# Two-layer modulated transformer block: attention, Fourier mixing, gated feed-forward, pooling

A Trainium2 kernel in Tile, and a series of changes to it. Each change is traced through the code, then its result is given.

The kernel keeps the residual `h` in SBUF as eight 128-row slabs and updates it in place through a mixer (attention plus a Fourier branch), a feed-forward layer, a pooling mixer and a second feed-forward layer. `Norm` squares the slabs on ScalarE and GpSimd, sums them over partitions with matmuls against `ones`, and turns the sum into a reciprocal root that `norm_apply` multiplies in. Weights and activations are split into a high and a low part, and `passes` accumulates three matmuls per product in PSUM. Tiles of one tag share `bufs` slots: the squares of `h` that `nx` takes, `rows` and `nrm_u` all draw on the eight `tmp` slots of `pb`. Tile derives the semaphores from the order in which the code reads and writes each tile, and a few `issue_after` blocks add ordering on one engine.

## The inputs

The reference program's inputs, by name, type and shape:

~~~text
x: float32 [1, 512, 1024]
c: float32 [1, 1024]
ctx: float32 [1, 256, 1024]
c_ctx: float32 [1024]
ada_w: float32 [2, 1024, 6144]
ada_b: float32 [2, 6144]
norm_mix_g: float32 [2, 1024]
norm_ffn_g: float32 [2, 1024]
mix_in_w: float32 [1, 1024, 1280]
mix_out_w: float32 [1, 1024, 1024]
attn_sink: float32 [1, 8]
pool_w: float32 [1, 4, 256, 256]
pool_scale: float32 [1, 1024]
ffn_w1: float32 [2, 1024, 2816]
ffn_w3: float32 [2, 1024, 2816]
ffn_w2: float32 [2, 2816, 1024]
final_g: float32 [1024]
~~~

## The kernel

This version passes the check below. Parts that the changes do not touch are left out, as marked.

~~~python
from contextlib import ExitStack
import concourse.bass as bass
import concourse.tile as tile
from concourse import mybir
from concourse.masks import make_identity
from concourse._compat import with_exitstack
F32 = mybir.dt.float32
F32R = mybir.dt.float32r
BF16 = mybir.dt.bfloat16
AF = mybir.ActivationFunctionType
ALU = mybir.AluOpType
AX = mybir.AxisListType
PSUM = bass.MemoryType.PSUM
P = 128
T = 512
L = 256
KT = 8
D = 1024
NHID = 22
GROUPS = [(0, 8), (8, 8), (16, 6)]
EPS = 1e-6
WINS = (2, 4, 8, 16)
NEG = -1e38
TC_ARGS = {}
@with_exitstack
def kernel_body(
    ctx: ExitStack,
    tc: tile.TileContext,
    xT: bass.AP,
    cond: bass.AP,
    condR: bass.AP,
    ctxT: bass.AP,
    adaP: bass.AP,
    adaR: bass.AP,
    adaB: bass.AP,
    gains: bass.AP,
    sink: bass.AP,
    wa: bass.AP,
    wf: bass.AP,
# ... lines 40 to 49 left out
):
    nc = tc.nc
    cp = ctx.enter_context(tc.tile_pool(name="cp", bufs=1))
    wp_ = ctx.enter_context(tc.tile_pool(name="wp", bufs=3))
    pb = ctx.enter_context(tc.tile_pool(name="pb", bufs=2))
    mm = ctx.enter_context(tc.tile_pool(name="mm", bufs=3, space=PSUM))
    fl = ctx.enter_context(tc.tile_pool(name="fl", bufs=1, space=PSUM))
    ss = ctx.enter_context(tc.tile_pool(name="ss", bufs=2, space=PSUM))
    def act(out, in_, func=AF.Copy, **kw):
        return nc.scalar.activation(out=out, in_=in_, func=func, **kw)
    DVE, ACT, PE = mybir.EngineType.DVE, mybir.EngineType.Activation, mybir.EngineType.PE
    def last(engine):
        return next(q for q in reversed(nc.cur_bb.bb.instructions) if q.engine == engine)
    def pinned(engine, f, *a):
        with tc.issue_after(last(engine)):
            f(*a)
    def f32(ap):
        return ap.bitcast(F32)
    def big(name):
        return pb.tile([P, 4, T], F32R, tag="b8", bufs=4, name=name)
    def pick(pool, tag):
        return pb if tag == "tmp" else pool
    cond_sb = cp.tile([P, KT, 2], F32, name="cond_sb")
    nc.sync.dma_start(out=cond_sb, in_=cond)
    h = cp.tile([P, KT, T], F32, name="h")
    for i, j in ((0, 2), (2, 4), (4, 6), (6, 8)):
        nc.sync.dma_start(out=h[:, i:j, :], in_=xT[:, i:j, :])
    adaB_sb = cp.tile([P, 2, 48], F32, name="adaB_sb")
    g_sb = cp.tile([P, 6, KT], F32, name="g_sb")
    sink_sb = cp.tile([P, 8], F32, name="sink_sb")
    ones = cp.tile([P, P], F32, name="ones")
    nc.vector.memset(ones, 1.0)
    eps = cp.tile([P, 1], F32, name="eps")
    nc.vector.memset(eps, EPS)
    ident = cp.tile([P, P], F32, name="ident")
    make_identity(nc, ident)
    identb = cp.tile([P, P], BF16, name="identb")
    nc.vector.tensor_copy(identb, ident)
    mask_f = wp_.tile([P, 2, P], F32, tag="whi", bufs=3, name="mask_f")
    nc.vector.memset(mask_f, 0.0)
    nc.gpsimd.affine_select(out=mask_f[:, 0, :], in_=mask_f[:, 0, :], pattern=[[1, P]],
                            compare_op=ALU.is_ge, fill=NEG, base=0, channel_multiplier=-1)
    nc.gpsimd.affine_select(out=mask_f[:, 1, :], in_=mask_f[:, 1, :], pattern=[[-1, P]],
                            compare_op=ALU.is_ge, fill=NEG, base=0, channel_multiplier=1)
    mask = cp.tile([P, 2, P], BF16, name="mask")
    nc.vector.tensor_copy(mask, mask_f)
    nsink = cp.tile([P, 8], F32, name="nsink")
    condB = cp.tile([P, D], F32, name="condB")
    def raw_tile(n, name):
        return wp_.tile([P, n], F32, tag="raw", bufs=4, name=name)
    alt = {"pool": None}
    class Stream:
        def __init__(self, units, LD=4, LS=2):
            self.units, self.LD, self.LS, self.raw, self.ready, self.used = units, LD, LS, [], [], 0
        def load(self, n):
            while len(self.raw) < min(n, len(self.units)):
                src, m = self.units[len(self.raw)]
                self.raw.append(raw_tile(m, "w_r"))
                nc.sync.dma_start(out=self.raw[-1], in_=src)
        def fill(self, used):
            while len(self.ready) < min(used + self.LS, len(self.units)):
                k = len(self.ready)
                self.load(k + 1)
                n = self.units[k][1]
                pool, t = (wp_, "") if alt["pool"] is None or k % 2 == 0 else (alt["pool"], "2")
                hi = pool.tile([P, n], F32R, tag="whi" + t, bufs=3, name="w_h")
                act(hi, self.raw[k])
                lo = pool.tile([P, n], F32R, tag="wlo" + t, bufs=3, name="w_l")
                nc.vector.tensor_tensor(lo, self.raw[k], f32(hi), op=ALU.subtract)
                self.ready.append((hi, lo))
            self.load(used + self.LD)
        def get(self):
            self.used += 1
            self.fill(self.used)
            return self.ready[self.used - 1]
        def peek(self, n):
            self.load(self.used + n + 1)
            return self.raw[self.used + n]
    def passes(acc, w, m, start, stop):
        (wh, wl), (mh, ml) = w, m
        nc.tensor.matmul(acc, wh, mh, start=start, stop=False)
        nc.tensor.matmul(acc, wl, mh, start=False, stop=False)
        nc.tensor.matmul(acc, wh, ml, start=False, stop=stop)
    def ada_load(src, alloc):
        units = []
        for u in range(4):
            units.append(alloc())
            nc.sync.dma_start(out=units[-1], in_=src[:, 2 * u:2 * u + 2, :].rearrange("p k c -> p (k c)"))
        return units
    def ada_cols(rows, ps2, nt, ncond):
        for t in range(nt):
            nc.tensor.transpose(ps2[:, t * P:(t + 1) * P], rows[:, t * P:(t + 1) * P], ident)
        red = cp.tile([P, nt, ncond], F32, tag=f"adared{nt}", bufs=2, name="red")
        v = ps2.rearrange("p (t g c) -> p t c g", t=nt, g=4, c=32)[:, :, 0:ncond, :]
        nc.vector.tensor_reduce(out=red, in_=v, op=ALU.add, axis=AX.X)
        return red
    ada = [cp.tile([P, 48], F32, name=f"ada{l}") for l in range(2)]
    class AdaCols:
        def __init__(self, blocks):
            self.tasks = [(l, t) for l, t0 in blocks for t in range(t0, t0 + 8)]
            self.raw, self.done = [], 0
        def load(self, n):
            while len(self.raw) < min(n, len(self.tasks)):
                l, t = self.tasks[len(self.raw)]
                self.raw.append(raw_tile(1024, "ada_r"))
                nc.sync.dma_start(out=self.raw[-1], in_=adaR[48 * l + t])
        def step(self, ahead=1):
            if self.done == len(self.tasks):
                return
            self.load(self.done + 1)
            (l, t), r = self.tasks[self.done], self.raw[self.done]
            nc.vector.scalar_tensor_tensor(out=r, in0=r, scalar=1.0, in1=condB, op0=ALU.mult, op1=ALU.mult,
                                           accum_out=ada[l][:, t:t + 1])
            self.done += 1
            if t % 8 == 7:
                c = slice(t - 7, t + 1)
                nc.vector.tensor_tensor(ada[l][:, c], ada[l][:, c], adaB_sb[:, l, c], op=ALU.add)
            self.load(self.done + ahead)
    class Norm:
        def __init__(self, pool, n, warm_at=1, sq=("tmp", 8, "tmp", 8), eng=None, direct=1, pool_at=()):
            self.pool_at = pool_at
            self.pool, self.n, self.warm_at, self.sq, self.eng = pool, n, warm_at, sq, eng
            self.nacc, self.parts = KT - direct, []
        def add(self, kt, src):
            sq, n = self.sq, self.n
            s = pick(self.pool, sq[0] if kt else sq[2]).tile([P, n], F32, tag=sq[0] if kt else sq[2], bufs=sq[1] if kt else sq[3], name="sq")
            if kt in self.pool_at:
                nc.gpsimd.tensor_tensor(s, src, src, op=ALU.mult)
            else:
                act(s, src, AF.Square)
            if kt == self.warm_at:
                warm = cp.tile([P, 1], F32, tag="warm", bufs=2, name="warm")
                act(warm, s[:, 0:1], AF.Sqrt)
            if kt == 0 or kt >= self.nacc:
                self.parts.append(s)
            else:
                (self.eng or nc.vector).tensor_tensor(self.parts[0], self.parts[0], s, op=ALU.add)
        def rstd_cols(self, ps=None):
            if ps is None:
                ps = mm.tile([P, 512], F32, tag="mm", name="nrm_ps")
            nb = self.n // P
            for m, src_ in enumerate(self.parts):
                for b in range(nb):
                    nc.tensor.matmul(ps[:, b:b + 1], src_[:, b * P:(b + 1) * P], ones[:, 0:1],
                                     start=(m == 0 and b == 0), stop=(m == len(self.parts) - 1 and b == nb - 1))
            std = cp.tile([P, nb], F32, tag="stdc", bufs=2, name="std")
            act(std, ps[:, 0:nb], AF.Sqrt, scale=1.0 / D, bias=eps)
            rs = cp.tile([P, nb], F32, tag="stdc", bufs=2, name="rs")
            nc.vector.reciprocal(out=rs, in_=std)
            return rs
        def rstd(self, evac=False, banks=None):
            n, nb = self.n, self.n // P
            R = 32 * nb
            ps = banks[0] if banks else mm.tile([P, 512], F32, tag="mm", name="nrm_ps")
            for m, src_ in enumerate(self.parts):
                for b in range(nb):
                    nc.tensor.matmul(ps[32 * b:32 * b + 32, 0:P], ones[:, 0:32], src_[:, b * P:(b + 1) * P],
                                     start=(m == 0), stop=(m == len(self.parts) - 1), tile_position=(0, 32 * b))
            self.summed = last(PE)
            std = cp.tile([P, P], F32, tag="std", bufs=2, name="std")
            act(std[:R], ps[:R, 0:P], AF.Sqrt, scale=1.0 / D, bias=eps[:R])
            rs = cp.tile([P, P], F32, tag="std", bufs=2, name="rs")
            nc.vector.reciprocal(out=rs[:R], in_=std[:R])
            bc = banks[1] if banks else mm.tile([P, 512], F32, tag="mm", name="bc_ps")
            for b in range(nb):
                nc.tensor.matmul(bc[:, b * P:(b + 1) * P], ident[:R, 32 * b:32 * b + 1].broadcast_to([R, P]),
                                 rs[:R], start=True, stop=True)
            if not evac:
                return bc[:, :n]
            rstd = self.pool.tile([P, n], F32, tag="Uh" if n == T else "gr", bufs=1, name="rstd")
            act(rstd, bc[:, :n])
            return rstd
    class Lead:
        def __init__(self, l, A, alloc, wb):
            self.l, self.A, self.alloc, self.hs = l, A, alloc, []
            self.wb = [wb[:, 0:P], wb[:, P:2 * P]]
        def shift(self, m, raw):
            for k in range(KT):
                b, r = ada[self.l][:, 24 + k:25 + k], raw[:, k * P:(k + 1) * P]
                if k == 0:
                    nc.vector.tensor_scalar_mul(self.wb[m], r, b)
                else:
                    nc.vector.scalar_tensor_tensor(out=self.wb[m], in0=r, scalar=b, in1=self.wb[m], op0=ALU.mult,
                                                   op1=ALU.add)
        def add(self, kt):
            hi, lo = self.alloc(kt, 0), self.alloc(kt, 1)
            scaled(h[:, kt, :], self.A[:, kt:kt + 1], hi, lo)
            self.hs.append((hi, lo))
        def product(self):
# ... lines 239 to 241 left out
            self.hp = ss.tile([P, 1024], F32, tag="s", name="h_ps")
# ... lines 243 to 247 left out
            ps = mm.tile([P, 512], F32, tag="mm", name="sh_ps")
            for m in range(2):
                nc.tensor.matmul(ps[:, m:m + 1], self.wb[m], ones[:, 0:1], start=True, stop=True)
            b = cp.tile([P, 2], F32, tag="lb", bufs=1, name="lb")
            act(b, ps[:, 0:2])
            self.b = b
        def result(self, rstd, sf):
            rb = sf("rb")
            act(rb, rstd)
            rstd = rb
            z1 = sf("z1")
            nc.vector.tensor_tensor(z1, self.hp[:, 0:512], rstd, op=ALU.mult)
            si = sf("si")
            act(si, z1, AF.Silu, bias=self.b[:, 0:1])
            z3 = sf("z3")
            nc.vector.tensor_tensor(z3, self.hp[:, 512:1024], rstd, op=ALU.mult)
            av = sf("av")
            nc.vector.scalar_tensor_tensor(out=av, in0=z3, scalar=self.b[:, 1:2], in1=si, op0=ALU.add, op1=ALU.mult)
            return av
    def scaled(h_, a, hi, lo):
        act(hi, h_, scale=a)
        nc.vector.scalar_tensor_tensor(out=lo, in0=h_, scalar=a, in1=f32(hi), op0=ALU.mult, op1=ALU.subtract)
    def norm_apply(pool, src, n, rstd, A, B, hi, lo, late=None):
        u = pb.tile([P, n], F32, tag="tmp", bufs=8, name="nrm_u")
        nc.vector.scalar_tensor_tensor(out=u, in0=src, scalar=A, in1=rstd, op0=ALU.mult, op1=ALU.mult)
        act(hi, u, AF.Identity, bias=B)
        if late:
            late()
        def low():
            nc.vector.scalar_tensor_tensor(out=lo, in0=u, scalar=B, in1=f32(hi), op0=ALU.add, op1=ALU.subtract)
        if late is None:
            low()
        return low
    def scale_cols(l, t0, gi, name):
        a = cp.tile([P, KT], F32, name=name)
        nc.vector.scalar_tensor_tensor(out=a, in0=ada[l][:, t0:t0 + KT], scalar=1.0, in1=g_sb[:, gi, :],
                                       op0=ALU.add, op1=ALU.mult)
        return a
    def ffn_units(l):
        u = []
        for gi, (j0, nj) in enumerate(GROUPS):
            for j in range(j0, j0 + nj):
                u += [(w1[l, j], 1024), (w3[l, j], 1024)]
            u += [(w2a[l, gi, dt] if gi < 2 else w2b[l, dt], nj * P) for dt in range(KT)]
        return u
    def wo_unit(dt, half):
        return wo[dt][:, half * 512:half * 512 + 512], 512
    ws = Stream([(wf[i], 1024) for i in range(4)] + [wo_unit(dt, half) for half in range(2) for dt in range(KT)]
                + ffn_units(0) + [(wp[0], 1024), (wp[1], 1024)] + ffn_units(1))
    with ExitStack() as es:
        pa = es.enter_context(tc.tile_pool(name="pa", bufs=1))
        pt = es.enter_context(tc.tile_pool(name="pt", bufs=2))
        def sl(name, n=512, dt=F32, tag="tmp", bufs=8):
            return pick(pt, tag).tile([P, n], dt, tag=tag, bufs=bufs, name=name)
        condS = sl("condS", n=256, tag="gr", bufs=1).rearrange("p (k c) -> p k c", k=KT)
        nc.vector.memset(condS, 0.0)
        act(condS[:, :, 0:2], cond_sb, AF.Silu)
        warm = cp.tile([P, 1], F32, tag="warm", bufs=2, name="warm")
        act(warm, condS[:, 0, 0:1], AF.Sqrt, scale=0.0)
        nx = Norm(pt, T, warm_at=None, direct=3, pool_at=(1, 4))
        for k in range(KT):
            nx.add(k, h[:, k, :])
        xn = []
        s1 = ss.tile([P, 1024], F32, tag="s", name="s_kv")
        s2 = ss.tile([P, 1024], F32, tag="s", name="s_cx")
        rstd_x = nx.rstd(evac=True)
        ctx_sb = [sl("ctx_sb", tag="ft", bufs=4) for _ in range(4)]
        ctx_v = [ctx_sb[k // 2][:, (k % 2) * L:(k % 2 + 1) * L] for k in range(KT)]
        XH, XL = [[big(n) for _ in range(2)] for n in ("XH", "XL")]
        perm_sb = pa.tile([P, P], F32, name="perm_sb")
        St = sl("St", tag="Ul", bufs=1)
        misc = s2[:, 512:1024]
        mcols, nu = [], [0]
        def unit():
            nu[0] += 1
            return raw_tile(512, "ada_q") if nu[0] % 3 == 0 else sl("ada_q", tag="q", bufs=8)
        adau = []
        def ada_rows(units, ps, n):
            for u, r in enumerate(units):
                for k in range(2):
                    kt = 2 * u + k
                    g = kt % 4
                    nc.tensor.matmul(ps[32 * g:32 * g + 32, :], condS[:, kt, :], r[:, k * n:(k + 1) * n],
                                     start=(kt < 4), stop=(kt >= 4), tile_position=(0, 32 * g))
        def mod_rows(kt):
            ada_rows(adau[kt], misc[:, 0:256], 256)
            rows = sl("rows", n=256)
            act(rows, misc[:, 0:256])
            return rows
        def mod_cols(kt, rows):
            red = ada_cols(rows, misc[:, 256:512], 2, 2)
            m = cp.tile([P, 2, 2], F32, name=f"mcol{kt}")
            b = adaB_sb[:, 0, kt:kt + 9:8]
            nc.vector.tensor_tensor(m, red, b.unsqueeze(2).broadcast_to([P, 2, 2]), op=ALU.add)
            a = cp.tile([P, 2], F32, name=f"acol{kt}")
            nc.vector.tensor_scalar(a, m[:, 1, :], 1.0, g_sb[:, 0, kt:kt + 1], op0=ALU.add, op1=ALU.mult)
            mcols.append((a, m))
        wkv = []
        war = []
        def load_kt(kt):
            raw = sl("wa_r", n=774, tag="d3", bufs=8)[:, 0:768]
            adau.append(ada_load(adaP[kt], unit))
            if kt == 0:
                nc.sync.dma_start(out=adaB_sb, in_=adaB)
                nc.sync.dma_start(out=g_sb, in_=gains)
            nc.sync.dma_start(out=raw, in_=wa[kt])
            war.append(raw)
        wsp = []
        def split_w(kt):
            raw = war[kt]
            wh = wp_.tile([P, 512], F32R, tag="whi", bufs=3, name="wa_h")
            act(wh, raw[:, 0:512])
            wl = wp_.tile([P, 512], F32R, tag="wlo", bufs=3, name="wa_l")
            nc.vector.tensor_tensor(wl, raw[:, 0:512], f32(wh), op=ALU.subtract)
            if kt % 2 == 0:
                wkv.append([sl("wkv", n=640, dt=F32R, tag="p", bufs=10) for _ in range(2)])
            kh, kl = [t[:, (kt % 2) * 256:(kt % 2) * 256 + 256] for t in wkv[-1]]
            act(kh, raw[:, 512:768])
            nc.vector.tensor_tensor(kl, raw[:, 512:768], f32(kh), op=ALU.subtract)
            wsp.append((wh, wl, kh, kl))
        def prep_x(kt):
            a, m = mcols[kt]
            xh, xl = XH[kt // 4][:, kt % 4, :], XL[kt // 4][:, kt % 4, :]
            norm_apply(pt, h[:, kt, :], T, rstd_x, a[:, 0:1], m[:, 0, 0:1], xh, xl)
            xn.append((xh, xl))
        def project_x(kt, tiles):
            wh, wl, kh, kl = wsp[kt]
            for j in tiles:
                if j < 2:
                    w = (kh[:, j * P:(j + 1) * P], kl[:, j * P:(j + 1) * P])
                else:
                    w = (wh[:, (j - 2) * P:(j - 1) * P], wl[:, (j - 2) * P:(j - 1) * P])
                passes(accs[j], w, xn[kt], kt == 0, kt == KT - 1)
        cn = []
        def prep_ctx(kt):
            a, m = mcols[kt]
            c = sl("cn", dt=F32R, tag="gf"[kt % 2], bufs=(2, 4)[kt % 2])
            ch, cl = c[:, 0:L], c[:, L:2 * L]
            norm_apply(pt, ctx_v[kt], L, rstd_c, a[:, 1:2], m[:, 0, 1:2], ch, cl)
            cn.append((ch, cl))
        def project_ctx(kt):
            for j in range(2):
                c0 = (kt % 2) * 256 + j * P
                w = [t[:, c0:c0 + P] for t in wkv[kt // 2]]
                passes(s2[:, j * L:(j + 1) * L], w, cn[kt], kt == 0 and j == 0, kt == KT - 1 and j == 1)
        dh, dl = [], []
        def dft_constants():
            for c0, n in ((0, 772), (772, 774)):
                dr = raw_tile(n, "dft_r")
                nc.sync.dma_start(out=dr, in_=dft[:, c0:c0 + n])
                a = sl("dh", n=774, dt=F32R, tag="d3", bufs=8)
                act(a[:, :n], dr)
                b = sl("dl", n=774, dt=F32R, tag="d3", bufs=8)
                nc.vector.tensor_tensor(b[:, :n], dr, f32(a[:, :n]), op=ALU.subtract)
                dh.append(a)
                dl.append(b)
        acol = AdaCols([(0, 16), (0, 24), (0, 32)])
        for kt in range(3):
            load_kt(kt)
        r0 = last(ACT)
        with tc.issue_after(nx.summed):
            rows = mod_rows(0)
        mod_cols(0, rows)
        a0 = last(DVE)
        prep_x(0)
        with tc.issue_after(a0), tc.issue_after(r0):
            split_w(0)
        split_w(1)
        accs = [s1[:, 0:512], s1[:, 512:1024]]
        accs += [mm.tile([P, 512], F32, tag="mm", name=f"q_ps{j}") for j in range(3)]
        accs.append(fl.tile([P, 512], F32, tag="fl", name="q_ps3"))
        rows = mod_rows(1)
        for kt in range(KT):
            if kt + 3 < KT:
                load_kt(kt + 3)
            project_x(kt, (0,))
            if kt + 1 < KT:
                mod_cols(kt + 1, rows)
                prep_x(kt + 1)
            project_x(kt, (1, 2, 3))
            if kt + 2 < KT:
                rows = mod_rows(kt + 2)
                split_w(kt + 2)
            if kt == 3:
                for i in range(4):
                    nc.sync.dma_start(out=ctx_sb[i], in_=ctxT[:, 2 * i:2 * i + 2, :].rearrange("p k t -> p (k t)"))
                nc.sync.dma_start(out=sink_sb, in_=sink)
                nc.vector.tensor_scalar_mul(nsink, sink_sb, -1.0)
                nc.sync.dma_start(out=perm_sb, in_=rope[:, 0:P])
                nc.sync.dma_start(out=St, in_=rope[:, P + 512:P + 1024])
                nc.sync.dma_start(out=condB, in_=condR)
                act(condB, condB, AF.Silu)
            if kt == 5:
                ncx = Norm(pt, L, sq=("g", 2, "f", 4))
                for k in range(KT):
                    ncx.add(k, ctx_v[k])
            project_x(kt, (4, 5))
            if kt == 6:
                Ct = sl("Ct", tag="Uh", bufs=1)
                nc.sync.dma_start(out=Ct, in_=rope[:, P:P + 512])
                rstd_c = ncx.rstd(evac=True, banks=(misc[:, 0:128], misc[:, 256:512]))
                for k in range(3):
                    prep_ctx(k)
                dft_constants()
                ws.fill(0)
        KH = [sl(f"KH{i}", n=774, dt=F32R, tag="d3", bufs=8) for i in range(2)]
        KL = [sl(f"KL{i}", n=774, dt=F32R, tag="d3", bufs=8) for i in range(2)]
        QS = [sl(f"QS{i}", dt=F32R, tag="q", bufs=8) for i in range(8)]
        VS = pa.tile([P, 6, 2, 64], F32, name="VS")
        def take(src, sw):
            r0 = sl("r_0", n=640, tag="p", bufs=10)[:, 0:512]
            act(r0, src)
            return r0, sw
        def swap(r0, sw):
            nc.tensor.matmul(sw, perm_sb, r0, start=True, stop=True)
            t1 = sl("r_t1")
            nc.gpsimd.tensor_tensor(t1, r0, Ct, op=ALU.mult)
            return t1, sw
        def rot(t1, sw):
            t2 = sl("r_t2")
            nc.vector.tensor_tensor(t2, sw, St, op=ALU.mult)
            r = sl("r_r")
            nc.vector.tensor_tensor(r, t1, t2, op=ALU.add)
            return r
        def split_k(src, c0, n):
            for kv in range(2):
                a, b = slice(64 * kv, 64 * kv + 64), slice(64 - 64 * kv, 128 - 64 * kv)
                act(KH[kv][a, c0:c0 + n], src[a, :])
                nc.vector.tensor_tensor(KL[kv][a, c0:c0 + n], src[a, :], f32(KH[kv][a, c0:c0 + n]), op=ALU.subtract)
                act(KH[kv][b, c0:c0 + n], src[a, :])
                act(KL[kv][b, c0:c0 + n], f32(KL[kv][a, c0:c0 + n]))
        def split_q(j, r):
            for kv in range(2):
                a, b = slice(64 * kv, 64 * kv + 64), slice(64 - 64 * kv, 128 - 64 * kv)
                q = QS[4 * kv + j]
                act(q[a, :], r[a, :])
                nc.vector.tensor_tensor(q[b, :], r[a, :], f32(q[a, :]), op=ALU.subtract)
        def values(c, v, vp):
            n = v.shape[-1] // P
            for b in range(n):
                nc.tensor.transpose(vp[:, b * P:(b + 1) * P], v[:, b * P:(b + 1) * P], ident)
            act(VS[:, c:c + n, :, :].rearrange("p b k d -> p (b k d)"), vp)
        qps = accs[2:]
        k0 = take(s1[:, 0:512], s1[:, 0:512])
        q3 = take(qps[3], None)
        vt = [sl("vt"), sl("vt", n=L)]
        for k in range(2):
# ... lines 495 to 497 left out
        q0 = take(qps[0], qps[0])
        act(vt[0], s1[:, 512:1024])
        for k in range(2, KT):
            if k + 3 < KT:
# ... lines 502 to 508 left out
        q2 = take(qps[2], qps[2])
        def dcon(t, c0, n, rows=P):
            return (dh[t][:rows, c0:c0 + n], dl[t][:rows, c0:c0 + n])
        CD, SD = dcon(0, 0, P), dcon(0, P, P)
        CE = [dcon(0, 256 + 258 * i, 258) for i in range(2)]
        SO = [dcon(1, 258 * i, 258) for i in range(2)]
        RW = dcon(1, 516, 258, rows=2)
        us = []
        def fourier_in(i):
            w = ws.get()
            fp = fl.tile([P, 512], F32, tag="fl", name="f_ps")
            for kt in range(KT):
                s_ = slice(kt * P, (kt + 1) * P)
                passes(fp, (w[0][:, s_], w[1][:, s_]), xn[kt], kt == 0, kt == KT - 1)
                if kt == KT - 1:
                    us.append(sl("f_sb", tag="f", bufs=4))
                    act(us[-1], fp)
                yield
        def fourier_dft(i):
            f = us[i]
            U = sl("U", n=514, tag="ft", bufs=4)
            nc.vector.memset(U[:, 257:259], 0.0)
            nc.vector.tensor_copy(U[:, 0:257:256], f[:, 0:257:256])
            nc.vector.tensor_tensor(U[:, 1:256], f[:, 1:256], f[:, 511:256:-1], op=ALU.add)
            nc.vector.tensor_tensor(U[:, 259:514], f[:, 1:256], f[:, 511:256:-1], op=ALU.subtract)
            uh = sl("Uh", n=514, dt=F32R, tag="Uh", bufs=1)
# ... lines 535 to 538 left out
            gp = fl.tile([P, 512], F32, tag="fl", name="g_ps")
# ... lines 540 to 547 left out
            ep = fl.tile([P, 512], F32, tag="fl", name="e_ps")
# ... lines 549 to 560 left out
            op = fl.tile([P, 512], F32, tag="fl", name="o_ps")
# ... lines 562 to 571 left out
        def blocks(i):
            return [b for b in (i - 1, i, i + 1) if 0 <= b < 4]
        def scores(i, jp, s_, st):
# ... lines 575 to 580 left out
            sp = ss.tile([P, 1024], F32, tag="s", name="s_ps")
            for c, (k0, n) in ((lo_, (b0 * P, nb * P)), (512, (512, 256))):
                nc.tensor.matmul(sp[:, c:c + n], q, KH[kv][:, k0:k0 + n], start=True, stop=False)
                nc.tensor.matmul(sp[:, c:c + n], q, KL[kv][:, k0:k0 + n], start=False, stop=(c == 512))
            masks = [(b, 0 if b < i else 1) for b in blocks(i) if b != i]
# ... lines 586 to 590 left out
            nc.vector.tensor_reduce(out=mx, in_=sp[:, lo_:hi_], op=ALU.max, axis=AX.X)
            nc.vector.tensor_scalar(nm[:, c1:c1 + 1], mx, -0.125, nsink[:, 4 * kv + j:4 * kv + j + 1],
                                    op0=ALU.mult, op1=ALU.min)
            p = sl("p", n=640, tag="p", bufs=10)
            act(p[:, :hi_ - lo_], sp[:, lo_:hi_], AF.Exp, scale=0.125, bias=nm[:, c1:c1 + 1],
                accum_out=sm[:, c1:c1 + 1])
            Ps[c1] = p
        def recip(jp, nm, sm):
            d4 = sl("d4", n=4, tag="d4", bufs=2)
            nc.vector.tensor_tensor(d4.rearrange("p (k j) -> p k j", k=2), nm.rearrange("p (k j) -> p k j", k=2),
                                    sink_sb.rearrange("p (k j) -> p k j", k=2)[:, :, 2 * jp:2 * jp + 2], op=ALU.add)
            e4 = sl("e4", n=4, tag="e4", bufs=2)
            act(e4, d4, AF.Exp)
            s4 = sl("s4", n=4, tag="s4", bufs=2)
            nc.vector.tensor_tensor(s4, sm, e4, op=ALU.add)
            r4 = sl("r4", n=4, tag="r4", bufs=4)
            nc.vector.reciprocal(out=r4, in_=s4)
            return r4
        def attn_out(i, jp, st):
            kbs = blocks(i) + [4, 5]
            N = len(kbs)
            nm, sm, Ps = st
            def turn(n):
                tp = mm.tile([P, 512], F32, tag="mm", name="t_ps")
                for c in range(4):
                    nc.tensor.transpose(tp[:, c * P:(c + 1) * P], Ps[c][:, n * P:(n + 1) * P], ident)
                th = sl("th")
                act(th, tp)
                return th
            ops = mm.tile([P, 512], F32, tag="mm", name="pv_ps")
            th = turn(0)
            r4 = recip(jp, nm, sm)
            for n in range(N):
                nxt = turn(n + 1) if n + 1 < N else None
                for kv in range(2):
                    nc.tensor.matmul(ops[64 * kv:64 * kv + 64, 0:256], VS[:, kbs[n], kv, :],
                                     th[:, 256 * kv:256 * kv + 256], start=(n == 0), stop=(n == N - 1),
                                     tile_position=(0, 64 * kv))
                th = nxt
                yield
            rp = mm.tile([P, 512], F32, tag="mm", name="rb_ps")
            for j in range(2):
                for kv in range(2):
                    c = 2 * kv + j
                    nc.tensor.matmul(rp[64 * kv:64 * kv + 64, j * P:(j + 1) * P],
                                     r4[:, c:c + 1].broadcast_to([P, 64]), ident, start=True, stop=True,
                                     tile_position=(0, 64 * kv))
            rb = sl("rb")[:, 0:256]
            act(rb, rp[:, 0:256])
            o = sl("o")[:, 0:256]
            nc.vector.tensor_tensor(o, ops[:, 0:256], rb, op=ALU.mult)
            ov = o.rearrange("p (j t) -> p j t", j=2)
            oh = OH[:, 2 * jp:2 * jp + 2, i * P:(i + 1) * P]
            act(oh, ov)
            nc.vector.tensor_tensor(OL[:, 2 * jp:2 * jp + 2, i * P:(i + 1) * P], ov, f32(oh), op=ALU.subtract)
            yield
        def mix_part(dt, half, mh, ml):
            w = ws.get()
            acc = (fl if half == 0 else mm).tile([P, 512], F32, tag="fl" if half == 0 else "mm", name="mo_ps")
            for k in range(4):
                s_ = slice(k * P, (k + 1) * P)
                passes(acc, (w[0][:, s_], w[1][:, s_]), (mh[:, k, :], ml[:, k, :]), k == 0, k == 3)
                if k == 3:
                    nc.vector.scalar_tensor_tensor(out=h[:, dt, :], in0=acc, scalar=ada[0][:, 16 + dt:17 + dt],
                                                   in1=h[:, dt, :], op0=ALU.mult, op1=ALU.add)
                yield
        def inputs():
            for n in range(4):
                yield from fourier_in(n)
        def dfts():
            for n in range(4):
                yield from fourier_dft(n)
        def mixes():
            for dt in range(KT):
                yield from mix_part(dt, 0, YH, YL)
        f_in, f_dft, f_mix = inputs(), dfts(), mixes()
        def run(gen, n):
            for _ in range(n):
                next(gen, None)
        def stats():
            return sl("nm", n=4, tag="nm", bufs=4), sl("sm", n=4, tag="sm", bufs=4), [None] * 4
        run(f_in, 4)
        kc = s2[:, 0:256]
        act(vt[1], s2[:, 256:512])
        split_k(kc, 512, 256)
        r = rot(*q0)
        split_q(0, r)
        q1 = swap(*q1)
        run(f_in, 4)
        vp = ss.tile([P, 1024], F32, tag="s", name="v_ps")
# ... lines 681 to 685 left out
        for s_ in range(4):
# ... lines 687 to 690 left out
            if s_ == 1:
                q3 = swap(q3[0], mm.tile([P, 512], F32, tag="mm", name="sw_ps"))
# ... lines 693 to 695 left out
        ADA, DFT, MIX = (2, 2, 2, 2, 4, 4, 4, 4), (0, 5, 5, 6, 0, 0, 0, 0), (0, 0, 0, 0, 9, 9, 8, 6)
        def fill(u, n, N):
            def due(c):
                return c[u] * (n + 1) // N - c[u] * n // N
            if u == 0:
                run(f_in, 2)
            run(f_dft, due(DFT))
            run(f_mix, due(MIX))
            for _ in range(due(ADA)):
                pinned(DVE, acol.step)
        for u, (i, jp) in enumerate(units):
            out = attn_out(i, jp, st)
            if u < 7:
                st = stats()
            for n in range(len(blocks(i)) + 2):
                if u < 7 and n < 4:
                    scores(*units[u + 1], n, st)
                next(out)
                fill(u, n, len(blocks(i)) + 2)
            if u == 0:
                run(f_in, 32)
                YH, YL, OH, OL = [big(n) for n in ("YH", "YL", "OH", "OL")]
            for _ in out:
                pass
        run(f_mix, 32)
        while acol.done < len(acol.tasks):
            acol.step()
        nrm = Norm(pt, T)
        Af = scale_cols(0, 32, 2, "Af0")
        lead = Lead(0, Af, lambda kt, m: sl("hA", n=(512, 640)[m], dt=F32R, tag="qp"[m], bufs=(8, 10)[m])[:, 0:512],
                    sl("wb", tag="g", bufs=2))
        for dt in range(KT):
            for _ in mix_part(dt, 1, OH, OL):
                pass
            nrm.add(dt, h[:, dt, :])
            lead.add(dt)
        rstd = nrm.rstd()
        lead.product()
    pf = ctx.enter_context(tc.tile_pool(name="pf", bufs=2))
    alt["pool"] = pf
    def sf(name, n=512, dt=F32, tag="tmp", bufs=8):
        return pick(pf, tag).tile([P, n], dt, tag=tag, bufs=bufs, name=name)
    acol1 = AdaCols([(0, 40)] + [(1, 8 * k) for k in range(6)])
    def ffn(l, rstd, A, lead, each=None):
        nrm = Norm(pf, T)
        hn, late = [], []
        for kt in range(KT):
            if kt % 4 == 0:
                HH, HL = big("hnh"), big("hnl")
            hh, hl = HH[:, kt % 4, :], HL[:, kt % 4, :]
            late.append(norm_apply(pf, h[:, kt, :], T, rstd, A[:, kt:kt + 1], ada[l][:, 24 + kt:25 + kt], hh, hl,
                                   late[-1] if late else (lambda: None)))
            hn.append((hh, hl))
        late[-1]()
        for gi, (j0, nj) in enumerate(GROUPS):
            a = []
            for j in range(j0, j0 + nj):
                if j == 0:
                    av = lead.result(rstd, sf)
                else:
                    wA, wB = ws.get(), ws.get()
                    hp = ss.tile([P, 1024], F32, tag="s", name="h_ps")
# ... lines 758 to 770 left out
                if l == 0 and j > 1:
                    for _ in range(3):
                        acol1.step()
            for dt in range(KT):
                wh, wl = ws.get()
                acc = mm.tile([P, 512], F32, tag="mm", name="w2_ps")
# ... lines 777 to 779 left out
                nc.vector.scalar_tensor_tensor(out=h[:, dt, :], in0=acc, scalar=ada[l][:, 40 + dt:41 + dt],
                                               in1=h[:, dt, :], op0=ALU.mult, op1=ALU.add)
                if gi == len(GROUPS) - 1:
                    nrm.add(dt, h[:, dt, :])
                    if each:
                        each(dt)
        return nrm
    xs, A1, PX = [], [], []
    bh = pf.tile([P, 4, 536], F32R, tag="bh", bufs=1, name="bh")
    bl = pf.tile([P, 4, 16], F32R, tag="bl", bufs=1, name="bl")
    def pool_band_load(g):
        br = raw_tile(536, "band_r")
        nc.sync.dma_start(out=br, in_=band[:, 536 * g:536 * g + 536])
        act(bh[:, g, :], br)
        for c, o in ((0, 0), (8, 384)):
            nc.vector.tensor_tensor(bl[:, g, c:c + 8], br[:, o:o + 8], f32(bh[:, g, o:o + 8]), op=ALU.subtract)
# ... lines 796 to 809 left out
    def pool_in(kt):
        if kt == 0:
            A1.append(scale_cols(1, 8, 1, "Am1"))
        if kt % 4 == 0:
            PX.append((big("pxh"), big("pxl")))
        xs.append([t[:, kt % 4, :] for t in PX[-1]])
        scaled(h[:, kt, :], A1[0][:, kt:kt + 1], *xs[-1])
        if kt < 4:
            pool_band_load(kt)
        if kt in (5, 6):
            pool_shift(kt - 5)
    nrm = ffn(0, rstd, Af, lead, pool_in)
    rs_c = nrm.rstd_cols()
    G1 = cp.tile([P, KT], F32, name="G1")
# ... lines 824 to 826 left out
    def pool_z(g):
# ... lines 828 to 830 left out
        zp = ss.tile([P, 1024], F32, tag="s", name="z_ps")
# ... lines 832 to 851 left out
    def pool_band(g, zs):
        for t in range(2):
            dt = 2 * g + t
            acc = mm.tile([P, 512], F32, tag="mm", name="pl_ps")
# ... lines 856 to 868 left out
    for u in range(2):
        ps = mm.tile([P, 512], F32, tag="mm", name="wsh_ps")
# ... lines 871 to 890 left out
    def kt_major(a):
        return c_(a.reshape(-1, P, a.shape[-1]).transpose(1, 0, 2))
    def unit(a):
        k, m = a.shape
        return c_(a.reshape(k // P, P, m // P, P).transpose(2, 1, 0, 3)).reshape(m // P, P, k)
    def cols(a):
        return c_(a.reshape(-1, P).T)
# ... lines 898 to 953 left out
def kernel(**inputs):
# ... lines 955 to 962 left out
    for name, a in host.items():
        arrays[f"in_{name}_dram"] = a
        args.append(nc.dram_tensor(f"in_{name}_dram", a.shape, _mybir.dt.from_np(a.dtype), kind="ExternalInput").ap())
    args.append(nc.dram_tensor("out_0_dram", (KT, P, T), _mybir.dt.from_np(_np.dtype("float32")),
# ... lines 967 to 973 left out
~~~

## The check

Each version is built for the chip and then run in the instruction-level simulator with its race detector on. The run must end, and the outputs must be finite and agree with the reference within bounds. A version can fail by a data race (a PSUM bank conflict among them), a semaphore race, a deadlock, NaN or inf, wrong values, a read of memory that it has not written, or a refusal by the build. The simulator fills memory that was never written with NaN and refuses most reads of bytes that still belong to an earlier tile. Tile gives a tile its slot at its first write; tiles of one tag take their slots in the order in which the code first writes them, while other ready work may be reordered; a deadlock over slots is found when the kernel is built.

## Change 1, to the kernel above

~~~diff
--- before.py
+++ after.py
@@ -404,14 +404,14 @@
         acol = AdaCols([(0, 16), (0, 24), (0, 32)])
         for kt in range(3):
             load_kt(kt)
-        r0 = last(ACT)
-        with tc.issue_after(nx.summed):
-            rows = mod_rows(0)
-        mod_cols(0, rows)
-        a0 = last(DVE)
+        nc.sync.dma_start(out=sink_sb, in_=sink)
+        mod_cols(0, mod_rows(0))
+        for k in range(KT):
+            nx.add(k, h[:, k, :])
+        rstd_x = nx.rstd(banks=(s1[:, 0:512], s2[:, 0:512]))
+        split_w(0)
         prep_x(0)
-        with tc.issue_after(a0), tc.issue_after(r0):
-            split_w(0)
+        nc.vector.tensor_scalar_mul(nsink, sink_sb, -1.0)
         split_w(1)
         accs = [s1[:, 0:512], s1[:, 512:1024]]
         accs += [mm.tile([P, 512], F32, tag="mm", name=f"q_ps{j}") for j in range(3)]
~~~

The change drops the `issue_after` blocks around the first projection step, loads `sink_sb` there, and adds a second round of `nx.add` calls and a second `nx.rstd`, into banks of `s1` and `s2`. Two things are to be checked: whether `nx.parts` counts each square of `h` exactly once in the `rstd_x` that `prep_x` reads, and whether every `tmp` tile can get a slot while `nx.parts` is still in use.

`nx` is built with `direct=3`, so `nacc` is 5. The first round of `add` appends square 0, adds squares 1 to 4 into `parts[0]`, and appends 5, 6 and 7: four entries. `rstd` does not empty the list. In the second round square 0 is appended again, squares 1 to 4 go into the same old `parts[0]`, and 5 to 7 are appended. The eight entries now hold every square of `h` exactly twice. The second `rstd` sums all eight, so its root is that of 2·mean + `EPS`, and `rstd_x` comes out at about 0.707 of its value. `prep_x` multiplies `h` by it and adds the unscaled shift, so the scaled term of every `xn` is 29% short for the attention projections and the Fourier branch. Their result is added to an unscaled `h`, so no later norm cancels it.

The slots hold. Four old parts and the new square 0 keep five of eight `tmp` slots, squares 1 to 4 pass through the other three, and 5 to 7 then fill them. `nrm_u` waits for the summing matmuls, which need no later `tmp` tile. The build succeeds, and the output is wrong.

Verdict: it gives wrong values.

Result: the version gave wrong values.

~~~text
output 0 (1, 512, 1024): relative error 6.492e-01 (under 2e-2 is asked for); farthest at (0, 364, 621): 2.296320915222168 for -3.978228807449341
~~~

## Change 2, to the kernel above

~~~diff
--- before.py
+++ after.py
@@ -72,11 +72,14 @@
     cond_sb = cp.tile([P, KT, 2], F32, name="cond_sb")
     nc.sync.dma_start(out=cond_sb, in_=cond)
     h = cp.tile([P, KT, T], F32, name="h")
-    for i, j in ((0, 2), (2, 4), (4, 6), (6, 8)):
-        nc.sync.dma_start(out=h[:, i:j, :], in_=xT[:, i:j, :])
+    for i in range(4):
+        nc.sync.dma_start(out=h[:, 2 * i:2 * i + 2, :], in_=xT[:, 2 * i:2 * i + 2, :])
     adaB_sb = cp.tile([P, 2, 48], F32, name="adaB_sb")
+    nc.sync.dma_start(out=adaB_sb, in_=adaB)
     g_sb = cp.tile([P, 6, KT], F32, name="g_sb")
+    nc.sync.dma_start(out=g_sb, in_=gains)
     sink_sb = cp.tile([P, 8], F32, name="sink_sb")
+    nc.sync.dma_start(out=sink_sb, in_=sink)
     ones = cp.tile([P, P], F32, name="ones")
     nc.vector.memset(ones, 1.0)
     eps = cp.tile([P, 1], F32, name="eps")
@@ -94,6 +97,7 @@
     mask = cp.tile([P, 2, P], BF16, name="mask")
     nc.vector.tensor_copy(mask, mask_f)
     nsink = cp.tile([P, 8], F32, name="nsink")
+    nc.vector.tensor_scalar_mul(nsink, sink_sb, -1.0)
     condB = cp.tile([P, D], F32, name="condB")
     def raw_tile(n, name):
         return wp_.tile([P, n], F32, tag="raw", bufs=4, name=name)
@@ -205,7 +209,6 @@
                 for b in range(nb):
                     nc.tensor.matmul(ps[32 * b:32 * b + 32, 0:P], ones[:, 0:32], src_[:, b * P:(b + 1) * P],
                                      start=(m == 0), stop=(m == len(self.parts) - 1), tile_position=(0, 32 * b))
-            self.summed = last(PE)
             std = cp.tile([P, P], F32, tag="std", bufs=2, name="std")
             act(std[:R], ps[:R, 0:P], AF.Sqrt, scale=1.0 / D, bias=eps[:R])
             rs = cp.tile([P, P], F32, tag="std", bufs=2, name="rs")
@@ -303,14 +306,14 @@
         nc.vector.memset(condS, 0.0)
         act(condS[:, :, 0:2], cond_sb, AF.Silu)
         warm = cp.tile([P, 1], F32, tag="warm", bufs=2, name="warm")
-        act(warm, condS[:, 0, 0:1], AF.Sqrt, scale=0.0)
-        nx = Norm(pt, T, warm_at=None, direct=3, pool_at=(1, 4))
+        act(warm, ones[:, 0:1], AF.Sqrt)
+        nx = Norm(pt, T, warm_at=None, direct=KT, pool_at=(1, 4))
         for k in range(KT):
             nx.add(k, h[:, k, :])
         xn = []
         s1 = ss.tile([P, 1024], F32, tag="s", name="s_kv")
         s2 = ss.tile([P, 1024], F32, tag="s", name="s_cx")
-        rstd_x = nx.rstd(evac=True)
+        rstd_x = nx.rstd(banks=(s1[:, 0:512], s2[:, 0:512]))
         ctx_sb = [sl("ctx_sb", tag="ft", bufs=4) for _ in range(4)]
         ctx_v = [ctx_sb[k // 2][:, (k % 2) * L:(k % 2 + 1) * L] for k in range(KT)]
         XH, XL = [[big(n) for _ in range(2)] for n in ("XH", "XL")]
@@ -347,9 +350,6 @@
         def load_kt(kt):
             raw = sl("wa_r", n=774, tag="d3", bufs=8)[:, 0:768]
             adau.append(ada_load(adaP[kt], unit))
-            if kt == 0:
-                nc.sync.dma_start(out=adaB_sb, in_=adaB)
-                nc.sync.dma_start(out=g_sb, in_=gains)
             nc.sync.dma_start(out=raw, in_=wa[kt])
             war.append(raw)
         wsp = []
@@ -404,14 +404,9 @@
         acol = AdaCols([(0, 16), (0, 24), (0, 32)])
         for kt in range(3):
             load_kt(kt)
-        r0 = last(ACT)
-        with tc.issue_after(nx.summed):
-            rows = mod_rows(0)
-        mod_cols(0, rows)
-        a0 = last(DVE)
+        split_w(0)
+        mod_cols(0, mod_rows(0))
         prep_x(0)
-        with tc.issue_after(a0), tc.issue_after(r0):
-            split_w(0)
         split_w(1)
         accs = [s1[:, 0:512], s1[:, 512:1024]]
         accs += [mm.tile([P, 512], F32, tag="mm", name=f"q_ps{j}") for j in range(3)]
@@ -431,8 +426,6 @@
             if kt == 3:
                 for i in range(4):
                     nc.sync.dma_start(out=ctx_sb[i], in_=ctxT[:, 2 * i:2 * i + 2, :].rearrange("p k t -> p (k t)"))
-                nc.sync.dma_start(out=sink_sb, in_=sink)
-                nc.vector.tensor_scalar_mul(nsink, sink_sb, -1.0)
                 nc.sync.dma_start(out=perm_sb, in_=rope[:, 0:P])
                 nc.sync.dma_start(out=St, in_=rope[:, P + 512:P + 1024])
                 nc.sync.dma_start(out=condB, in_=condR)
@@ -667,6 +660,10 @@
         def run(gen, n):
             for _ in range(n):
                 next(gen, None)
+        def pinned(engine, f, *a):
+            last = next(q for q in reversed(nc.cur_bb.bb.instructions) if q.engine == engine)
+            with tc.issue_after(last):
+                f(*a)
         def stats():
             return sl("nm", n=4, tag="nm", bufs=4), sl("sm", n=4, tag="sm", bufs=4), [None] * 4
         run(f_in, 4)
@@ -702,7 +699,7 @@
             run(f_dft, due(DFT))
             run(f_mix, due(MIX))
             for _ in range(due(ADA)):
-                pinned(DVE, acol.step)
+                pinned(mybir.EngineType.DVE, acol.step)
         for u, (i, jp) in enumerate(units):
             out = attn_out(i, jp, st)
             if u < 7:
~~~

The change loads the small inputs at the start, sums all eight squares directly, leaves `rstd_x` in PSUM, drops the `issue_after` ordering at the start and defines `pinned` locally. Two things are to be checked: whether the `tmp` slots hold all eight squares until `nx.rstd` has summed them, and whether `s2[:, 0:512]` keeps `rstd_x` until the last `prep_x` has read it.

With `direct=KT`, `nacc` is 0, so `add` appends every square and adds none together: eight tiles of tag `tmp`, which has `bufs=8` in `pb`. No earlier line writes a `tmp` tile. The next one is `rows` in `mod_rows(0)`. It needs a slot that a square gives back once its four matmuls in `nx.rstd` have read it. Those matmuls need only the squares, `ones` and `s1[:, 0:512]`, so eight slots suffice and no circle forms.

`rstd_x` is `s2[:, 0:512]`, one bank. `misc` is `s2[:, 512:1024]`, the other bank, and `mod_rows`, `mod_cols` and `ncx.rstd` write no other part of PSUM. The other printed writer of the first bank is `project_ctx`, which reads `cn[kt]`. `cn` is first filled at the end of step `kt == 6`, after that step's `prep_x(7)`, so Tile makes the overwrite wait. In `norm_apply` only `in1` lies in PSUM, and the Trainium skill's PSUM page allows a VectorE instruction one such tensor input.

`sink_sb` is loaded above the multiply that reads it, and `summed` goes together with its use.

Verdict: it passes the check.

Result: the version passed the check.

## Change 3, on top of change 2

~~~diff
--- before.py
+++ after.py
@@ -72,14 +72,11 @@
     cond_sb = cp.tile([P, KT, 2], F32, name="cond_sb")
     nc.sync.dma_start(out=cond_sb, in_=cond)
     h = cp.tile([P, KT, T], F32, name="h")
-    for i in range(4):
-        nc.sync.dma_start(out=h[:, 2 * i:2 * i + 2, :], in_=xT[:, 2 * i:2 * i + 2, :])
     adaB_sb = cp.tile([P, 2, 48], F32, name="adaB_sb")
     nc.sync.dma_start(out=adaB_sb, in_=adaB)
     g_sb = cp.tile([P, 6, KT], F32, name="g_sb")
     nc.sync.dma_start(out=g_sb, in_=gains)
     sink_sb = cp.tile([P, 8], F32, name="sink_sb")
-    nc.sync.dma_start(out=sink_sb, in_=sink)
     ones = cp.tile([P, P], F32, name="ones")
     nc.vector.memset(ones, 1.0)
     eps = cp.tile([P, 1], F32, name="eps")
@@ -97,7 +94,6 @@
     mask = cp.tile([P, 2, P], BF16, name="mask")
     nc.vector.tensor_copy(mask, mask_f)
     nsink = cp.tile([P, 8], F32, name="nsink")
-    nc.vector.tensor_scalar_mul(nsink, sink_sb, -1.0)
     condB = cp.tile([P, D], F32, name="condB")
     def raw_tile(n, name):
         return wp_.tile([P, n], F32, tag="raw", bufs=4, name=name)
@@ -306,14 +302,11 @@
         nc.vector.memset(condS, 0.0)
         act(condS[:, :, 0:2], cond_sb, AF.Silu)
         warm = cp.tile([P, 1], F32, tag="warm", bufs=2, name="warm")
-        act(warm, ones[:, 0:1], AF.Sqrt)
+        act(warm, condS[:, 0, 0:1], AF.Sqrt, scale=0.0)
         nx = Norm(pt, T, warm_at=None, direct=KT, pool_at=(1, 4))
-        for k in range(KT):
-            nx.add(k, h[:, k, :])
         xn = []
         s1 = ss.tile([P, 1024], F32, tag="s", name="s_kv")
         s2 = ss.tile([P, 1024], F32, tag="s", name="s_cx")
-        rstd_x = nx.rstd(banks=(s1[:, 0:512], s2[:, 0:512]))
         ctx_sb = [sl("ctx_sb", tag="ft", bufs=4) for _ in range(4)]
         ctx_v = [ctx_sb[k // 2][:, (k % 2) * L:(k % 2 + 1) * L] for k in range(KT)]
         XH, XL = [[big(n) for _ in range(2)] for n in ("XH", "XL")]
@@ -350,6 +343,9 @@
         def load_kt(kt):
             raw = sl("wa_r", n=774, tag="d3", bufs=8)[:, 0:768]
             adau.append(ada_load(adaP[kt], unit))
+            if kt == 0:
+                for i in range(4):
+                    nc.sync.dma_start(out=h[:, 2 * i:2 * i + 2, :], in_=xT[:, 2 * i:2 * i + 2, :])
             nc.sync.dma_start(out=raw, in_=wa[kt])
             war.append(raw)
         wsp = []
@@ -404,9 +400,14 @@
         acol = AdaCols([(0, 16), (0, 24), (0, 32)])
         for kt in range(3):
             load_kt(kt)
+        nc.sync.dma_start(out=sink_sb, in_=sink)
+        mod_cols(0, mod_rows(0))
+        for k in range(KT):
+            nx.add(k, h[:, k, :])
+        rstd_x = nx.rstd(banks=(s1[:, 0:512], s2[:, 0:512]))
         split_w(0)
-        mod_cols(0, mod_rows(0))
         prep_x(0)
+        nc.vector.tensor_scalar_mul(nsink, sink_sb, -1.0)
         split_w(1)
         accs = [s1[:, 0:512], s1[:, 512:1024]]
         accs += [mm.tile([P, 512], F32, tag="mm", name=f"q_ps{j}") for j in range(3)]
~~~

The change moves the loads of `h` into `load_kt(0)`, moves the `sink_sb` load to just before `mod_cols(0, mod_rows(0))`, and moves the squares, `nx.rstd` and the `nsink` product to after it. Two things are to be checked: whether `h` and `sink_sb` are written before every instruction that reads them, and whether the `tmp` tag has slots for `rows`, all eight squares and the `nrm_u` tile in their new order.

`load_kt(0)` now issues four `dma_start` calls that fill `h[:, 0:2, :]` through `h[:, 6:8, :]`, all eight slabs. The early `nx.add` loop is gone, so the first readers of `h` are the squares after `mod_cols(0, mod_rows(0))`, followed by `prep_x(0)`; both stand after the loop over `load_kt`. `sink_sb` is loaded directly after that loop, and its first reader, the multiply into `nsink`, comes after `prep_x(0)`. Tile makes each read wait for the DMA issued above it. `adaB_sb` and `g_sb` keep their loads at the top, ahead of `mod_cols`.

The `tmp` tag has eight slots. `rows` is written first and takes one, and squares 0 to 6 take the other seven. Square 7 waits for the slot of `rows`, which is free once the two transposes in `ada_cols` have read it; these need `rows`, `ident` and `misc`, never a square. All eight squares are then held. `nrm_u` waits for the 32 matmuls of `nx.rstd`, which read squares and `ones` and write `s1[:, 0:512]`. Each wait ends at work that needs no later `tmp` tile.

Verdict: it passes the check.

Result: the version passed the check.

## Change 4, on top of change 3

~~~diff
--- before.py
+++ after.py
@@ -57,12 +57,6 @@
     ss = ctx.enter_context(tc.tile_pool(name="ss", bufs=2, space=PSUM))
     def act(out, in_, func=AF.Copy, **kw):
         return nc.scalar.activation(out=out, in_=in_, func=func, **kw)
-    DVE, ACT, PE = mybir.EngineType.DVE, mybir.EngineType.Activation, mybir.EngineType.PE
-    def last(engine):
-        return next(q for q in reversed(nc.cur_bb.bb.instructions) if q.engine == engine)
-    def pinned(engine, f, *a):
-        with tc.issue_after(last(engine)):
-            f(*a)
     def f32(ap):
         return ap.bitcast(F32)
     def big(name):
@@ -344,8 +338,8 @@
             raw = sl("wa_r", n=774, tag="d3", bufs=8)[:, 0:768]
             adau.append(ada_load(adaP[kt], unit))
             if kt == 0:
-                for i in range(4):
-                    nc.sync.dma_start(out=h[:, 2 * i:2 * i + 2, :], in_=xT[:, 2 * i:2 * i + 2, :])
+                nc.sync.dma_start(out=adaB_sb, in_=adaB)
+                nc.sync.dma_start(out=g_sb, in_=gains)
             nc.sync.dma_start(out=raw, in_=wa[kt])
             war.append(raw)
         wsp = []
~~~

The change deletes the engine aliases and the outer `last` and `pinned`, and in `load_kt(0)` puts loads of `adaB_sb` and `g_sb` in place of the loop that loads `h`. Two things are to be checked: whether every remaining use of the deleted names finds a definition, and whether `h` is filled from `xT` before `nx.add` and `prep_x` read it.

The version it starts from defines a second `pinned` beside `run`, which finds the latest instruction through its own local variable `last` and takes the engine as an argument. `fill` calls it as `pinned(mybir.EngineType.DVE, acol.step)`. `Norm.rstd` there no longer sets `summed`, and the first projection step uses neither `last` nor an alias. No printed line needs a deleted name.

`h = cp.tile([P, KT, T], F32, name="h")` names the tile and loads nothing. In the version it starts from, the only printed copy from `xT` was the four-part loop in `load_kt(0)`. The diff puts loads of `adaB_sb` and `g_sb` there, two tiles already loaded at the top. No printed `dma_start` now has `h` as its destination. The first readers are the eight calls `nx.add(k, h[:, k, :])` after `mod_cols(0, mod_rows(0))`: ScalarE squares six slabs, and GpSimd squares slabs 1 and 4 through `pool_at`. The first write of `h` would come from `mix_part`, far below, and that also reads `h`. The squares therefore read `h` while it is unwritten.

Verdict: it reads memory that it has not written, or goes out of bounds.

Result: the version read memory that it had not written, or went out of bounds.

~~~text
RuntimeError: Attempt to read data for sbuf tensor h_75 (id: 7) accessed memory that's uninitialized
~~~

## Change 5, to the kernel above

~~~diff
--- before.py
+++ after.py
@@ -72,10 +72,10 @@
     cond_sb = cp.tile([P, KT, 2], F32, name="cond_sb")
     nc.sync.dma_start(out=cond_sb, in_=cond)
     h = cp.tile([P, KT, T], F32, name="h")
-    for i, j in ((0, 2), (2, 4), (4, 6), (6, 8)):
-        nc.sync.dma_start(out=h[:, i:j, :], in_=xT[:, i:j, :])
     adaB_sb = cp.tile([P, 2, 48], F32, name="adaB_sb")
+    nc.sync.dma_start(out=adaB_sb, in_=adaB)
     g_sb = cp.tile([P, 6, KT], F32, name="g_sb")
+    nc.sync.dma_start(out=g_sb, in_=gains)
     sink_sb = cp.tile([P, 8], F32, name="sink_sb")
     ones = cp.tile([P, P], F32, name="ones")
     nc.vector.memset(ones, 1.0)
~~~

The change replaces the loop that loads `h` near the start with loads of `adaB_sb` and `g_sb`, and leaves the loads of those two tiles in `load_kt(0)` as they are. Two things are to be checked: whether `adaB_sb` and `g_sb`, each the target of two `dma_start` calls, are settled when `mod_cols` reads them, and whether `h` holds `xT` when `nx.add` reads it.

`adaB_sb` and `g_sb` are each loaded at the top, and again in `load_kt(0)` under `if kt == 0:`. Both loads of a tile copy the same input over the whole tile, and Tile makes the second wait for the first because they write the same bytes. The first readers, in `mod_cols(0, rows)`, are issued after all three `load_kt` calls and wait for the second load. These two tiles are settled when they are read.

The lines taken out are `for i, j in ((0, 2), (2, 4), (4, 6), (6, 8)):` and its `dma_start` from `xT`. That was the only printed copy into `h`; `load_kt` here loads `adau`, the two small tiles and `wa`. After `nx = Norm(pt, T, warm_at=None, direct=3, pool_at=(1, 4))` the loop calls `nx.add(k, h[:, k, :])` for eight slabs, six squared on ScalarE and slabs 1 and 4 on GpSimd. No earlier instruction writes `h`, so these squares have no write to wait for and read the tile unwritten. `prep_x` and `mix_part`, which also read `h`, stand further down.

Verdict: it reads memory that it has not written, or goes out of bounds.

Result: the version read memory that it had not written, or went out of bounds.

~~~text
RuntimeError: Attempt to read data for sbuf tensor h_75 (id: 7) accessed memory that's uninitialized
~~~
